# A change to a kernel

A Trainium2 kernel in raw Bass. Each change is traced through the code before it is run; then its result is given, and at the end why.

## The inputs

From the reference program:

~~~python
D_MODEL = 1024
BATCH = 1
SEQ = 512
DEPTH = 1
N_MIXERS = 2
N_META = 16
FOX_HEADS = 16
FOX_HEAD_DIM = D_MODEL // FOX_HEADS
FOX_Q_BLOCK = 128
HGRN_EXPAND = 128
HGRN_HEADS = D_MODEL // HGRN_EXPAND
HGRN_DK = HGRN_EXPAND
HGRN_DV = D_MODEL // HGRN_HEADS
HGRN_CHUNK = 64
FFN_HIDDEN = -(-8 * D_MODEL // (3 * 256)) * 256
N_FOX = (DEPTH + N_MIXERS - 1) // N_MIXERS
N_HGRN = DEPTH // N_MIXERS
EPS = 1e-6
GLA_HEADS = 4
GLA_DK = D_MODEL // 2 // GLA_HEADS
GLA_DV = D_MODEL // GLA_HEADS
GLA_GATE_RANK = 16
GLA_GATE_TAU = 16.0
GLA_CHUNK = 64
GLA_IN = 2 * GLA_HEADS * GLA_DK + GLA_HEADS * GLA_DV + GLA_GATE_RANK + GLA_HEADS * GLA_DV
MLA_HEADS = 8
MLA_NOPE = 128
MLA_ROPE = 64
MLA_V = D_MODEL // MLA_HEADS
MLA_Q_LORA = D_MODEL // 4
MLA_KV_LORA = D_MODEL // 8
MLA_IN = MLA_Q_LORA + MLA_KV_LORA + MLA_ROPE
MLA_SCALE = (MLA_NOPE + MLA_ROPE) ** -0.5
ROPE_THETA = 10000.0
Q_BLOCK = 128
MOE_GROUPS = 8
MOE_PER_GROUP = 8
MOE_EXPERTS = MOE_GROUPS * MOE_PER_GROUP
def setup_inputs(seed=0):
    out = dict(first_inputs(seed))
    for name, value in second_inputs(seed + 1).items():
        if name != "x":
            out[name + "_2"] = value
    return out
def setup_inputs(seed=0):
    import zlib
    import numpy as np
    out = dict(_drawn_inputs(seed))
    spreads = {}
    factors = {'attn_norm': 3.454, 'fox_q_norm': 5.936, 'fox_k_norm': 4.235, 'ffn_norm': 4.125}
    for name, (base, spread) in spreads.items():
        noise = np.random.default_rng([zlib.crc32(name.encode()), seed]).standard_normal(out[name].shape)
        drawn = base * np.exp(spread * noise) if base else spread * noise
        out[name] = __import__('jax').numpy.asarray(drawn.astype(out[name].dtype))
    for name, factor in factors.items():
        out[name] = (out[name] * factor).astype(out[name].dtype)
    return out
~~~

## The kernel

This version passes the check below. Parts that the changes do not touch are left out, as marked.

~~~python
from contextlib import ExitStack
import concourse.bass as bass
from concourse import mybir
F32 = mybir.dt.float32
F32R = mybir.dt.float32r
I32 = mybir.dt.int32
U32 = mybir.dt.uint32
ALU = mybir.AluOpType
ACT = mybir.ActivationFunctionType
AX = mybir.AxisListType.X
P = 128
EPS = 1e-6
NEG = -1e30
W_SLOTS = 2
CK_SLOTS = 4
# ... lines 16 to 21 left out
        self.eng, self.sem, self.n = eng, sem, 0
# ... lines 23 to 33 left out
def program(nc, x, meta_tokens, attn_norm, ffn_norm, final_norm, fox_w_in, fox_b_f, fox_q_norm, fox_k_norm,
            fox_w_out, ffn_w_in, ffn_w_out, attn_norm_2, ffn_norm_2, final_norm_2, gla_w_in, gla_w_gate,
            gla_b_gate, gla_out_norm, gla_w_o, moe_w_group, moe_w_expert, moe_w1, moe_w3, moe_w2, out):
    _, SEQ, D = x.shape
    META = meta_tokens.shape[0]
    T = SEQ // P
    KD = D // P
    HEADS = fox_b_f.shape[1]
    HD = D // HEADS
    PAIRS = HEADS // 2
    L = META + SEQ
    FH = ffn_w_out.shape[1]
    FT = FH // P
    GH = 4
# ... lines 48 to 62 left out
    assert (META, HD, GK, GV, KF) == (16, 64, 128, 256, 2) and KD == 8 and T == 4
    c_dram = nc.dram_tensor("c_dram", [HEADS, L], F32)
    with ExitStack() as ctx:
        def sb(name, cols, dt=F32):
            return ctx.enter_context(nc.sbuf_tensor(name, [P, cols], dt))
        def sem(name):
            return ctx.enter_context(nc.semaphore(name))
        ps = ctx.enter_context(nc.psum_tensor("ps", [P, 8 * 512], F32))
        def bank(b, n=1):
            return ps[:, b * 512:(b + n) * 512]
# ... lines 73 to 75 left out
        wring, wsplit = with_halves("wring", W_SLOTS * 4096 + CK_SLOTS * 1024, W_SLOTS * 4096, CK_SLOTS * 1024)
# ... lines 77 to 80 left out
        mkv = sb("mkv", 2 * D)
# ... lines 82 to 91 left out
        ident = sb("ident", P)
# ... lines 93 to 109 left out
        half = sb("half", 2 * GH)
        alrT = xn_t[:, 0:SEQ]
        reset = xn_t[:, SEQ:2 * SEQ]
        xres = xres_t[:, :].rearrange("p (t d) -> p t d", t=T)
        hT = wring[:, W_SLOTS * 4096:].rearrange("p (k s) -> p k s", k=KD)
        hTh = [hTr[:, k * SEQ:(k + 1) * SEQ] for k in range(KD)]
        xn = xn_t[:, :].rearrange("p (t d) -> p t d", t=T)
        hTm = arena[:, 3584:3584 + KD * META].rearrange("p (k s) -> p k s", k=KD)
        hTm_h, hTm_l = (hTm2[:, i * KD * META:(i + 1) * KD * META].rearrange("p (k s) -> p k s", k=KD) for i in range(2))
        qkvg = big[:, :].rearrange("p (t n) -> p t n", t=T)
        metax = big[0:META, 0:D]
        metan = big[0:META, D:2 * D]
        at = [0]
        def part(n):
            at[0] += n
            return arena[:, at[0] - n:at[0]]
        qa, ka = (part(SEQ).rearrange("p (t d) -> p t d", t=T) for _ in range(2))
        KTm = part(PAIRS * META)
        QT = [part(SEQ) for _ in range(2)]
        KT = [part(L) for _ in range(2)]
        assert at[0] <= 3328
        cT = KT[0][0:HEADS, :]
        tail = W_SLOTS * 4096
        KEYS = [META + P * (i + 1) for i in range(T)]
        CB = sum(KEYS)
        cbs = [arena[:, 3328:3328 + 2 * CB], wring[:, tail:tail + 2 * CB]]
        cb = [[v[:, 2 * sum(KEYS[i + 1:]):2 * sum(KEYS[i:])].rearrange("p (e s) -> p e s", e=2) for i in range(T)] for v in cbs]
        Pb = [[wring[:, 4096 + (2 * i + e) * L:4096 + (2 * i + e + 1) * L] for e in range(2)] for i in range(3)]
        prod_o = wring[:, 4096 + 6 * L:4096 + 6 * L + SEQ]
# ... lines 139 to 145 stand in the diff
        newton = arena[:, 4096:4096 + 9 * HEADS]
        gain_rows = arena[0:NGAIN, 0:P]
        fT = arena[:, 1536:1536 + SEQ]
        early_halves = [(arenar[:, a:a + 512], arenar[:, b:b + 512]) for a, b in ((0, 512), (1152, 2176), (3712, 4224))]
        sg = [arena[:, 0:512], arena[:, 512:1024]]
        prod = [arena[:, 1024:1536], arena[:, 1536:2048]]
        FA = FT // 4 * 2 + 2
        act_h = [bigr[:, f * SEQ:(f + 1) * SEQ] for f in range(FA)]
        act_l = [bigr[:, (FA + f) * SEQ:(FA + f + 1) * SEQ] for f in range(FA)]
        hTl_first = [bigr[:, (k // 2) * 4 * D + 3 * D + (k % 2) * SEQ:(k // 2) * 4 * D + 3 * D + (k % 2 + 1) * SEQ] for k in range(KD)]
        hTl_later = [bigr[:, 12288 + k * SEQ:12288 + (k + 1) * SEQ] for k in range(KD)]
        qT = big[:, 0:2048].rearrange("p (h s) -> p h s", h=GH)
        kT = big[:, 2048:4096].rearrange("p (h s) -> p h s", h=GH)
        gz = big[:, 4096:6144].rearrange("p (h s) -> p h s", h=GH)
        gg = big[:, 6144:8192].rearrange("p (h s) -> p h s", h=GH)
        gv = big[:, 8192:12288].rearrange("p (t n) -> p t n", t=T)
        gr = xn
        qiT, ksT = gz, gg
        kst = mkv[:, :].rearrange("p (h t d) -> p h t d", h=GH, t=T)
        tmp1, D1, D2 = (arena[:, 4096 + 512 * i:4608 + 512 * i] for i in range(3))
        Ex = [arena[:, 2048 + 512 * i:2560 + 512 * i] for i in range(4)]
# ... lines 167 to 187 left out
        s_cst = sem("constants_made")
        s_pool = sem("pool_self")
        s_ms = sem("mean_square_ready")
        s_pw = sem("root_taken")
        s_dve = sem("dve_self")
        s_act = sem("act_self")
        s_ss = sem("squares_summed")
        s_xn = sem("normed")
        s_tp = sem("transposed")
        s_tpA = sem("transposed_out_act")
        s_tpD = sem("transposed_out_dve")
        s_mB = sem("proj_done")
        s_eA = sem("proj_out_act")
        s_eD = sem("proj_out_dve")
        s_sqh = sem("head_squares")
        s_rs = sem("head_rstd")
        s_hr = sem("head_roots")
        s_lf = sem("forget_log")
        s_c = sem("decay_ready")
        s_cd = sem("decay_rows_stored")
        s_cb = [[sem(f"decay_rows_in_{i}_{t}") for t in range(T)] for i in range(2)]
# ... lines 209 to 214 stand in the diff
        s_sp = sem("last_keys_read")
        s_mx = sem("row_max_ready")
        s_exp = sem("probs_ready")
        s_pn = sem("probs_normed")
        s_T = sem("probs_transposed")
        s_ptA = sem("probsT_out_act")
        s_pv = sem("pv_done")
        s_prod = sem("attn_out_gated")
        s_ohi = sem("attn_out_high_half")
        s_olo = sem("attn_out_low_half")
        s_mO = sem("outproj_done")
        s_res = sem("residual_added")
        s_mH = sem("gate_up_done")
        s_silu = sem("silu_done")
        s_hid = sem("hidden_ready")
        s_x2 = sem("x2_ready")
        s_yg = sem("row_times_final_norm")
        s_mG = sem("gla_proj_done")
        s_gA = sem("gla_proj_out_act")
        s_gD = sem("gla_proj_out_dve")
        s_er = sem("gla_gate_silu")
# ... lines 236 to 306 left out
        def add_tile(name, cols, parts, release=None, ends=None, hold=None):
# ... lines 308 to 310 left out
            view = wring[:, slot * 4096:slot * 4096 + k * cols].rearrange("p (k n) -> p k n", k=k)
# ... lines 312 to 326 left out
        unitsB = []
        for name, j in (("k", 0), ("f", 0), ("k", 1), ("q", 0), ("q", 1), ("g", 0), ("g", 1), ("v", 0), ("v", 1)):
            c0 = {"q": 0, "k": D, "v": 2 * D, "g": 3 * D, "f": 4 * D}[name] + j * 512
            if name == "f":
                unitsB += [("f", 0, 0, "D"), ("ft", 0, 0, "D")]
                chunk_at["f0"] = len(chunks)
                chunks.append(("f0", None))
                released.append((s_mB, len(unitsB) - 1))
                tile_at["f0"], tile_ready["f0"] = fweights, (s_wf, 16)
            else:
                if (name, j) in META_EARLY:
                    unitsB.append((name, j, T, "A"))
                unitsB += [(name, j, t, "A" if name == "g" else "AD"[t % 2]) for t in range(T)]
                ends = (s_mB, len(unitsB))
                if (name, j) == ("k", 0):
                    unitsB.append((name, j, T, "A"))
                hold = (s_mB, len(unitsB)) if name in "kv" else None
                if (name, j) == ("v", 1):
                    v1_done, hold = hold, (s_olo, PAIRS)
                add_tile(f"{name}{j}", 512, [(0, KD, 0, W0[:, :, c0:c0 + 512])], ends=ends, hold=hold)
            if (name, j) == ("k", 1):
                unitsB.append(("c", 0, 0, "D"))
            elif (name, j) == ("q", 0):
                unitsB += [("ct", 0, 0, "D"), ("cm", 0, 0, "D")]
        first_of = {v[:2]: u for u, v in reversed(list(enumerate(unitsB)))}
        unit_of = {v[:3]: u for u, v in enumerate(unitsB)}
# ... lines 353 to 395 left out
        rtw = mkv[:, 0:KD * NR].rearrange("p (k n) -> p k n", k=KD)
# ... lines 397 to 410 left out
        for end in (wo_end, ffn_end, len(chunks)):
            last_together(end)
        def high_half(act, c):
# ... lines 414 to 421 left out
            if c == attn_end:
                act.wait_ge(s_qkt, 2 * PAIRS + 1)
                act.wait_ge(s_S, NS - T)
                act.wait_ge(s_mx, 2 * (NS - T))
            if c == attn_end + len(early_halves):
                act.wait_ge(s_pv, 2 * PAIRS)
                act.wait_ge(s_mx, 2 * NS)
            act.copy(hi, src).then_inc(s_hi, 1)
# ... lines 430 to 457 left out
        def row_bank(t, i):
            return bank(ROW_BANKS[t][i]).rearrange("p (k s) -> p k s", k=4)
        def read_done(h, c):
            if c == 0:
                return h + 1
            if c == NCH - 1:
                return c * GH + h + 1
            return GH + (c - 1) // 2 * 2 * GH + 2 * h + (c - 1) % 2 + 1
        def headbank(h):
            return 1 + h % 2 * 2
        def evacs(units, u):
            return sum(v[3] == units[u][3] for v in units[:u + 1])
        def tile_wait(pe, name):
            s, n = tile_ready[name]
            pe.wait_ge(s, n)
        NS = PAIRS * T
        OB, QB = 6, 7
        def sbank(s, e, a, b):
            if a >= 512:
                return bank((s % 2) * 2 + e)[:, a - 112:b - 112]
            return bank((1 - s % 2) * 2 + e)[:, a:b]
# ... lines 479 to 485 stand in the diff
            return s_ptA, 2 * s + e + 1
        block = ctx.enter_context(nc.Block())
        at13 = [big[:, 0:4096], big[:, 6144:10240], wring[:, 0:4096], wring[:, 4096:8192], big[:, 12288:16384], hT_t[:, :]]
        at2 = [big[:, 4096:6144], big[:, 10240:12288], wring[:, tail:tail + 2048], wring[:, tail + 2048:tail + 4096], mkv[:, :]]
        def w13_slot(i):
            return at13[i].rearrange("p (g k n) -> p g k n", g=2, k=KD)
        def w2_slot(i):
            return at2[i].rearrange("p (k n) -> p k n", k=KF)
        W1 = moe_w1[0].rearrange("e (p k) n -> e p (k n)", k=KD)
        W3 = moe_w3[0].rearrange("e (p k) n -> e p (k n)", k=KD)
        WW2 = moe_w2[0].rearrange("e (p k) n -> e p (k n)", k=KF)
        BUNCHES = EXPERTS // BUNCH
        R = BUNCH * C
        assert R == P and EXPERTS % BUNCH == 0
        HG, YG = P // 2, D // 4
        msg = [arena[:, i * HG:(i + 1) * HG] for i in range(2)]
        mhid = [arena[:, 128 + i * HG:128 + (i + 1) * HG] for i in range(2)]
        mhT = [arena[:, 256 + i * 64:256 + i * 64 + KF * C] for i in range(2)]
        place = arena[:, 384:384 + R]
        val, gate2, gate_more, vrel, vover, gates = (arena[:, 512 + i * 2 * T:512 + (i + 1) * 2 * T] for i in range(6))
        gatecol = arena[:, 560:560 + BUNCHES + 1]
# ... lines 507 to 525 left out
        E0, M = (fixed[:, i * T * R:(i + 1) * T * R].rearrange("p (t r) -> p t r", t=T) for i in range(2))
# ... lines 527 to 556 left out
        ei_u = sb("ei_u", 8 * T, U32)
        ovf_i = sb("ovf_i", SPILL + 1, I32)
        @block.sync
        def _(sp):
            for t in range(T):
                sp.dma_start(xres[:, t, :], x[0, t * P:(t + 1) * P, :]).then_inc(s_x[t], 16)
            def decay_rows(p, i):
                if p >= 2:
                    sp.wait_ge(s_mx, 2 * (T * (p - 2) + i + 1))
                rows = c_dram[2 * p:2 * p + 2, 0:KEYS[i]].unsqueeze(0).to_broadcast([P, 2, KEYS[i]])
                sp.dma_start(cb[p % 2][i], rows).then_inc(s_cb[p % 2][i], 16)
            for w, (slot, dmas, release) in enumerate(tiles):
                name = tile_names[w]
                if name == "g1":
                    sp.wait_ge(s_eD, evacs(unitsB, first_of["cm", 0]))
                    sp.dma_start(c_dram[:, :], cT).then_inc(s_cd, 16)
                elif name == "wo0":
                    sp.wait_ge(s_mB, first_of["f", 0] + 1)
                    sp.dma_start(gainrow[:, :], final_norm.rearrange("(a n) -> a n", a=1).to_broadcast([P, D])).then_inc(s_row, 16)
                    sp.wait_ge(s_cd, 16)
                    sp.wait_ge(s_hr, 3)
                    for i in range(T):
# ... lines 579 to 584 stand in the diff
                        decay_rows(s // T, s % T)
                if w >= W_SLOTS:
                    sp.wait_ge(*tiles[w - W_SLOTS][2])
                for dst, src in dmas:
                    if w == 0:
                        for k in range(0, KD, 4):
                            sp.dma_start(dst[:, k:k + 4, :], src[:, k:k + 4, :]).then_inc(s_w[slot] if k else s_first, 16)
                    else:
                        sp.dma_start(dst, src).then_inc(s_w[slot], 16)
                if w == 0:
                    sp.dma_start(fweights, W0[:, :, 4 * D + HEADS - C:4 * D + HEADS]).then_inc(s_wf, 16)
                if w == W_SLOTS - 1:
                    sp.dma_start(bf[:, :], fox_b_f.to_broadcast([P, HEADS])).then_inc(s_small, 16)
                    sp.dma_start(outn[:, :], gla_out_norm.to_broadcast([P, GV])).then_inc(s_small, 16)
                    sp.wait_ge(s_wz, 1)
                    for g in range(4):
                        sp.dma_start(wgate[g * C:g * C + RANK, :], gla_w_gate[0]).then_inc(s_small, 16)
            def gate_up_in(e, j, last=None):
                w13 = w13_slot(j)
                if last is not None:
                    sp.wait_ge(s_gu, last)
# ... lines 606 to 651 left out
        def _(act):
# ... lines 653 to 659 left out
            for i, v in enumerate((fox_q_norm, fox_k_norm)):
                for e in range(2):
                    act.dma_start(gain_rows[rows + i:rows + i + 1, e * HD:(e + 1) * HD], v).then_inc(s_gin, 16)
# ... lines 663 to 680 left out
                    before(c)
                    high_half(act, c)
            act.wait_ge(s_meta, 16)
            squares(0, T, metax, META)
            for t in range(T):
                act.wait_ge(s_x[t], 16)
                squares(0, t, xres[:, t, :])
            high_halves(0, 2, lambda c: None)
            act.wait_ge(s_gain, 2)
            tp_out(0, gcols[:, 0:KD])
            def headsq(n, src, rows=P):
                if n >= 2:
                    act.wait_ge(s_rs, n - 1)
                act.activation(scr[n % 2][0:rows, :], src, ACT.Square).then_inc(s_sqh, 1)
            def proj_out(tile):
                for u, (name, j, t, eng) in enumerate(unitsB):
                    if eng == "A" and (name, j) == tile:
                        act.wait_ge(s_mB, u + 1)
                        if name == "g":
                            act.activation(gateT[j * T + t], bank(u % 8), ACT.Sigmoid).then_inc(s_eA, 1)
                            continue
# ... lines 702 to 707 stand in the diff
                            act.copy(qkvg[:, t, o:o + 512], bank(u % 8)).then_inc(s_eA, 1)
            g_at = chunk_at["g0"]
            def before_chunk(c):
                for tile in (("k", 0), ("k", 1), ("q", 0), ("q", 1), ("g", 0), ("g", 1), ("v", 0)):
                    if chunk_at[f"{tile[0]}{tile[1]}"] + KD - 1 + CK_SLOTS == c:
                        proj_out(tile)
                if c == chunk_at["k1"] + KD - 1:
                    act.wait_ge(s_lf, 1)
                    act.activation(zt[:, :], zt[:, :], ACT.Exp).then_inc(s_lf, 1)
                    act.wait_ge(s_lf, 2)
                    act.activation(zt[:, :], zt[:, :], ACT.Ln, bias=1.0).then_inc(s_lf, 1)
                n = c - (g_at + CK_SLOTS)
                if n == 0:
                    act.wait_ge(s_eA, evacs(unitsB, first_of["q", 1] + 2))
                    act.wait_ge(s_eD, evacs(unitsB, first_of["q", 1] + 3))
                if 0 <= n < 2 * T:
                    headsq(n, qkvg[:, n % T, n // T * D:(n // T + 1) * D])
                elif n == 2 * T:
                    headsq(n, mkv[0:META, 0:D], META)
                if c == chunk_at["g1"] + KD - 1:
                    act.wait_ge(s_rs, 10)
                    act.activation(rsq[:, :], ssq[:, :], ACT.Ln).then_inc(s_hr, 1)
# ... lines 730 to 736 left out
            act.activation(KTm, bank(3)[:, 0:PAIRS * META], ACT.Copy, scale=kgain).then_inc(s_qkA, 1)
            def qk_out(p, i):
# ... lines 739 to 741 left out
                src = bank(QB if p else 1 + i)
                if i == 0:
                    act.activation(QT[p % 2], src, ACT.Copy, scale=qgain).then_inc(s_qkA, 1)
                else:
                    if p == 0:
                        act.wait_ge(s_qkA, 2)
                    act.copy(KT[p % 2][:, 0:META], KTm[:, p * META:(p + 1) * META])
                    act.activation(KT[p % 2][:, META:L], src, ACT.Copy, scale=kgain).then_inc(s_qkA, 1)
            def exps(s):
                n = META + P * (s % T + 1)
                for e in range(2):
                    act.wait_ge(s_mx, 2 * s + e + 1)
                    v = Pb[s % 3][e][:, 0:n]
                    act.activation(v, v, ACT.Exp, scale=-1.0, bias=mxn[:, 2 * s + e:2 * s + e + 1],
                                   accum_out=rsum[:, 2 * s + e:2 * s + e + 1]).then_inc(s_exp, 1)
            def pt_out(s):
                i = s % T
                q = slice(i % 2 * P, (i % 2 + 1) * P)
                if i % 2 == 0:
                    wait(act, s_pv, 2 * (s // T - 1) + i // 2 + 1)
                if s == 2:
                    act.wait_ge(s_stage, 4)
# ... lines 764 to 770 stand in the diff
                act.wait_ge(s_prod, p + 1)
                act.copy(hTh[p], prod_o).then_inc(s_ohi, 1)
            qk_out(0, 0)
            act.wait_ge(s_cd, 16)
            qk_out(0, 1)
            proj_out(("v", 1))
            exps(0)
            for s in range(NS):
                p, i = divmod(s, T)
                if s + 1 < NS:
                    exps(s + 1)
                if i == 2 and p:
                    out_high(p - 1)
                pt_out(s)
                if i < 2 and p + 1 < PAIRS:
                    qk_out(p + 1, i)
                if p == PAIRS - 1 and i == 0:
                    high_half(act, attn_end)
                if p == PAIRS - 1 and i == 2:
                    high_half(act, attn_end + 1)
                    high_half(act, attn_end + 2)
            out_high(PAIRS - 1)
# ... lines 793 to 840 left out
            def before_gla(c):
# ... lines 842 to 849 left out
                for h, (j, k) in enumerate(HEAD_AT):
                    if c == chunk_at[f"gr{j}"] - ffn_end + k + CK_SLOTS:
                        act.wait_ge(s_gU, 2 * h + 1)
                        act.copy(kst[:, h, :, :], bank(headbank(h)).rearrange("p (t d) -> p t d", t=T)).then_inc(s_kst, 1)
# ... lines 854 to 861 left out
            def rows_out(t):
                for i in range(2):
                    act.wait_ge(s_rt, 2 * t + i + 1)
                    act.copy(row_high(t, i), row_bank(t, i)).then_inc(s_rtA, 1)
# ... lines 866 to 880 left out
            def turned_out(t):
                if t == 3:
                    act.wait_ge(s_lg, 2)
                for i in range(2):
                    act.wait_ge(s_tt, 2 * t + i + 1)
                    act.copy(tile_turned(t)[:, 4 * i:4 * i + 4, :], bank(TURN_BANKS[t % 2][i]).rearrange("p (k s) -> p k s", k=4)).then_inc(s_tc, 1)
# ... lines 887 to 900 left out
            act.copy(cnt, bank(LOGIT_BANKS[1])[:, 2 * EXPERTS:3 * EXPERTS]).then_inc(s_cntc, 1)
            def tokens_out(g, n):
                act.wait_ge(s_G, g * 2 + n + 1)
                act.copy(G[:, n * 512:(n + 1) * 512], bank(n)).then_inc(s_Ge, 1)
            def xT_out(g, i, b):
                act.wait_ge(s_xTp, g * 2 + i + 1)
                act.copy(xeT[:, 4 * i:4 * i + 4, :].rearrange("p k r -> p (k r)"), bank(b)).then_inc(s_xT, 1)
            def placesT_out(g, i, b):
                act.wait_ge(s_ST, g + 1)
                act.copy(S4[i], bank(b)).then_inc(s_S4, 1)
# ... lines 911 to 915 left out
            def y_out(b, j, rows):
                act.wait_ge(s_my, b + 1)
                for n in range(2):
                    last = act.copy(rows[:, n * YG:(n + 1) * YG], bank(6 + j % 2)[n * C:(n + 1) * C, 0:YG])
# ... lines 920 to 1002 left out
        def _(pe):
            def transposes(n, ready, added=0):
                if added:
                    pe.wait_ge(s_res, added)
                for t in range(T):
                    pe.wait_ge(*ready(t))
                    for k in range(KD):
                        last = pe.transpose(bank(k)[:, t * P:(t + 1) * P], xn[:, t, k * P:(k + 1) * P], ident[:, :])
# ... lines 1011 to 1026 left out
            pe.transpose(bank(6)[:, 0:NGAIN], gain_rows, ident[0:NGAIN, 0:NGAIN]).then_inc(s_gT, 1)
            pe.wait_ge(s_xn, 1)
            for k in range(KD):
                last = pe.transpose(bank(7)[:, k * META:(k + 1) * META], metan[:, k * P:(k + 1) * P], ident[0:META, 0:META])
# ... lines 1031 to 1033 left out
            def free(units, u, sA, sD):
                if u >= 8:
                    v = u - 8
                    pe.wait_ge(sA if units[v][3] == "A" else sD, evacs(units, v))
# ... lines 1038 to 1068 left out
            def meta_rows(name, j):
                u = unit_of[name, j, T]
                free(unitsB, u, s_eA, s_eD)
                for k in range(KD):
                    for g in range(4):
                        last = pe.matmul(bank(u % 8)[32 * g:32 * g + META, 0:P], hTm[:, k, :], tile_at[f"{name}{j}"][:, k, g * P:(g + 1) * P],
                                         start=(k == 0), stop=(k == KD - 1), skip_group_check=True)
                last.then_inc(s_mB, 1)
            def forget_by_head():
# ... lines 1078 to 1080 left out
                free(unitsB, u, s_eA, s_eD)
                free(unitsB, u + 1, s_eA, s_eD)
# ... lines 1083 to 1086 left out
            def in_groups(o, w, hTl):
                for a in range(0, KD, 4):
                    for n, half in enumerate((hTl, hTh)):
                        for g in range(4):
                            last = pe.matmul(o[g * C:(g + 1) * C, :], w[:, a + g, :], half[a + g].bitcast(F32), start=(a == 0 and n == 0),
                                             stop=(a == 4 and n == 1), skip_group_check=True)
                return last
            def forget_by_token():
                u = first_of["ft", 0]
                pe.wait_ge(s_eD, evacs(unitsB, u - 1))
# ... lines 1097 to 1100 left out
            def cumulated():
                pe.wait_ge(s_lf, 4)
                u = first_of["c", 0]
                free(unitsB, u, s_eA, s_eD)
# ... lines 1105 to 1114 left out
            def decay_rows():
                u = first_of["ct", 0]
                pe.wait_ge(s_c, 1)
                free(unitsB, u, s_eA, s_eD)
                for t in range(T):
                    last = pe.transpose(bank(u % 8)[0:HEADS, t * P:(t + 1) * P], ncc[:, t * HEADS:(t + 1) * HEADS], ident[:, :])
                last.then_inc(s_mB, 1)
                free(unitsB, u + 1, s_eA, s_eD)
                pe.transpose(bank((u + 1) % 8)[0:HEADS, 0:META], ncc[0:META, T * HEADS:(T + 1) * HEADS],
                             ident[0:META, 0:META]).then_inc(s_mB, 1)
            def meta_keys():
                pe.wait_ge(s_kam, 1)
                pe.wait_ge(s_eA, evacs(unitsB, unit_of["v", 0, T - 2]))
                pe.wait_ge(s_eD, evacs(unitsB, unit_of["v", 0, T - 1]))
                for p in range(PAIRS):
                    last = pe.transpose(bank(3)[:, p * META:(p + 1) * META], mkv[0:META, p * P:(p + 1) * P], ident[0:META, 0:META])
                last.then_inc(s_qkt, 1)
            def qk(p, i):
# ... lines 1133 to 1137 left out
                b = bank(QB if p else 1 + i)
                for t in range(T):
                    last = pe.transpose(b[:, t * P:(t + 1) * P], (qa, ka)[i][:, t, :], ident[:, :])
                last.then_inc(s_qkt, 1)
            def scores(s):
# ... lines 1143 to 1145 left out
                    pe.wait_ge(s_qkA, 2 * p + 3)
                if s >= 2:
                    pe.wait_ge(s_mx, 2 * (s - 1))
                if i == 0 and p:
                    pe.wait_ge(s_sp, p)
                mid = [0, n - P * ((i + 1) // 2), min(n, 512)] if i else [0, n]
                todo = [(s, a, b) for a, b in zip(mid, mid[1:])] + ([(s + 1, 512, L)] if i == T - 2 else [])
                for r, a, b in todo:
                    for e in range(2):
                        d = slice(e * HD, (e + 1) * HD)
                        last = pe.matmul(sbank(r, e, a, b), QT[p % 2][d, r % T * P:(r % T + 1) * P], KT[p % 2][d, a:b], start=True, stop=True)
                last.then_inc(s_S, 1)
            def ptrans(s):
                i = s % T
                for e in range(2):
                    pe.wait_ge(s_pn, 2 * s + e + 1)
                    if s:
                        pe.wait_ge(*probsT_out(s - 1, e))
                    v = Pb[s % 3][e]
                    for j in range(i + 1):
                        last = pe.transpose(ptbank(e)[:, P * j:P * (j + 1)], v[:, META + P * j:META + P * (j + 1)], ident[:, :])
# ... lines 1167 to 1190 stand in the diff
                    cumulated()
                elif name == "ct":
                    decay_rows()
                elif name == "f":
                    forget_by_head()
                else:
                    project(unitsB, (name, j) == ("k", 0), name, j, 0, hTl_first, name != "g", s_eA, s_eD, s_mB)
                    if (name, j) == ("k", 0):
                        meta_rows(name, j)
            def banks_free(units, sA, sD):
                pe.wait_ge(sA, sum(v[3] == "A" for v in units))
                pe.wait_ge(sD, sum(v[3] == "D" for v in units))
            def early_sums(k):
                w = chunk("wo0", k)
                if k == 0:
                    pe.wait_ge(s_mx, 2 * NS)
                pe.wait_ge(s_olo, k + 1)
                for t in range(T):
                    last = three(bank(t), cut((hTh[k], hTl_first[k]), t * P, (t + 1) * P), w, k == 0, False)
                last.then_inc(s_ck, 1)
            pe.wait_ge(s_qkA, 3)
            scores(0)
            banks_free(unitsB, s_eA, s_eD)
            scores(1)
            for s in range(NS):
# ... lines 1216 to 1223 left out
                if i < 2 and p + 1 < PAIRS:
# ... lines 1225 to 1227 left out
            pv(PAIRS - 1, 1)
# ... lines 1229 to 1257 left out
            def attn_banks():
                pe.wait_ge(*probsT_out(NS - 1, 1))
                pe.wait_ge(s_prod, PAIRS)
# ... lines 1261 to 1263 left out
            def rows_turned(t):
# ... lines 1265 to 1269 left out
                for i in range(2):
                    for q in range(4):
                        k = 4 * i + q
                        last = pe.transpose(bank(ROW_BANKS[t][i])[:, q * P:(q + 1) * P], xn[:, t, k * P:(k + 1) * P], ident[:, :])
# ... lines 1274 to 1353 left out
            def head_units(h):
# ... lines 1355 to 1360 left out
                for t in range(T):
                    last = pe.transpose(bank(headbank(h))[:, t * P:(t + 1) * P], ksT[:, h, t * P:(t + 1) * P], ident[:, :])
# ... lines 1363 to 1367 left out
            for j in range(2):
                for k in range(KD):
                    w = chunk(f"gr{j}", k)
                    for t in range(T):
                        if k == 0 and j == 0:
                            pe.wait_ge(s_gD, evacs(unitsG, max(u for u, v in enumerate(unitsG) if v[:3] == ("v", 0, t))))
# ... lines 1374 to 1391 left out
            def in_tile(t):
                for h in range(GH):
                    if t >= 2:
                        pe.wait_ge(s_go, (t - 2) * GH + (h | 1) + 1)
                    last = pe.matmul(obank(h, t), atm[:, h, t, :], gv[:, t, h * GV:(h + 1) * GV], start=(h % 2 == 0), stop=False,
                                     skip_group_check=True)
                    if t == 0:
                        last.then_inc(s_in, 1)
            def from_states(cs):
                for h in range(GH):
                    for c in cs:
                        rows = slice(c % 2 * CH, (c % 2 + 1) * CH)
                        pe.wait_ge(s_S2, (c - 1) * GH + h + 1)
                        pe.matmul(obank(h, c // 2)[rows, :], qiT[:, h, c * CH:(c + 1) * CH], St[:, h, c % 2, :],
                                  start=False, stop=(c % 2 == 1), skip_group_check=True).then_inc(s_in, 1)
# ... lines 1407 to 1420 left out
            def turned(t):
                pe.wait_ge(s_res, 28 + t + 1)
                for i in range(2):
                    wait(pe, s_tc, 2 * (t - 2) + i + 1)
                    for q in range(4):
                        k = 4 * i + q
                        last = pe.transpose(bank(TURN_BANKS[t % 2][i])[:, q * P:(q + 1) * P], xres[:, t, k * P:(k + 1) * P], ident[:, :])
# ... lines 1428 to 1442 left out
            def added_up(p, parts):
                for i, (m, v, at) in enumerate(parts):
                    n = v.shape[1]
                    last = pe.matmul(bank(LOGIT_BANKS[p])[:, at * EXPERTS:(at + n) * EXPERTS].rearrange("p (t n) -> p t n", t=n), m[:, :], v,
                                     start=(i == 0 and at == 0), stop=(i == len(parts) - 1), skip_group_check=True)
# ... lines 1448 to 1467 left out
            def xT(g, i, b):
                pe.wait_ge(s_Ge, g * 2 + 2)
                v = G.rearrange("p (m k) -> p k m", k=KD)
                for k in range(4):
                    last = pe.transpose(bank(b)[:, k * R:(k + 1) * R], v[:, 4 * i + k, :], ident[:, :])
                last.then_inc(s_xTp, 1)
            def placesT(g, b):
                for t in range(T):
                    last = pe.transpose(bank(b)[:, t * P:(t + 1) * P], one_hots(g)[1][:, t, :], ident[:, :])
                last.then_inc(s_ST, 1)
            def gate_up(j, slot, r, ready):
                w13 = w13_slot(slot)
                o = bank(2 + j % 2)
                for k in range(KD):
# ... lines 1482 to 1484 left out
                    for i in range(4):
                        last = pe.matmul(o[i * C:(i + 1) * C, 0:2 * HG], xeT[:, k, r * C:(r + 1) * C], w[:, :, i // 2, :, i % 2],
                                         start=(k == 0), stop=(k == KD - 1), skip_group_check=True)
# ... lines 1488 to 1492 left out
            def hidden(j):
                for i in range(2):
                    r = slice(i * HG, (i + 1) * HG)
                    last = pe.matmul(bank(4)[r, 0:HG], mhid[j % 2], ident[:, r], start=True, stop=True, skip_group_check=True)
# ... lines 1497 to 1501 left out
            def down(j, slot):
                w2 = w2_slot(slot)
                for k in range(KF):
                    for n in range(4):
                        last = pe.matmul(bank(6 + j % 2)[n * C:(n + 1) * C, 0:YG], mhT[j % 2][:, k * C:(k + 1) * C], w2[:, k, n * YG:(n + 1) * YG],
                                         start=(k == 0), stop=(k == KF - 1), skip_group_check=True)
# ... lines 1508 to 1659 left out
                wait(pe, s_add, 8 * (BUNCHES - 1) + i - 1)
                pe.matmul(bank(n), gated_places[:, t * P:(t + 1) * P], Y[:, n * 512:(n + 1) * 512], start=True, stop=True).then_inc(s_cm, 1)
        @block.vector
        def _(dve):
            me = Count(dve, s_dve)
            roots = Count(dve, s_ms)
            def rms_scale(dst, src, n):
                roots.inc(dve.tensor_scalar(dst, src, 1.0 / n, EPS, ALU.mult, ALU.add))
                dve.wait_ge(s_pw, roots.n)
            def tp_out(n, gain):
                for k in range(KD):
                    dve.wait_ge(s_tpA, KD * n + k + 1)
                    lo = (hTl_later if n else hTl_first)[k]
                    if gain is not None:
                        dve.scalar_tensor_tensor(out=lo, in0=bank(k), scalar=gain[:, k:k + 1], in1=hTh[k], op0=ALU.mult,
                                                 op1=ALU.subtract).then_inc(s_tpD, 1)
                    else:
                        dve.tensor_tensor(lo, bank(k), hTh[k], ALU.subtract).then_inc(s_tpD, 1)
            def normed_tile(t, n_ss):
                dve.wait_ge(s_ss, n_ss)
                rms_scale(rstd[:, t:t + 1], ss[:, t:t + 1], D)
                dve.tensor_scalar(xn[:, t, :], xres[:, t, :], rstd[:, t:t + 1], None, ALU.mult).then_inc(s_xn, 1)
# ... lines 1682 to 1687 stand in the diff
            def root_of_tile(t):
                dve.wait_ge(s_ss, t + 2)
                root_of(rstd[:, t:t + 1], ss[:, t:t + 1])
            def scaled_tile(t):
                dve.wait_ge(s_pw, t + 2)
                dve.tensor_scalar(xn[:, t, :], xres[:, t, :], rstd[:, t:t + 1], None, ALU.mult).then_inc(s_xn, 1)
            dve.wait_ge(s_ss, 1)
            root_of(rstd[0:META, T:T + 1], ss[0:META, T:T + 1])
            root_of_tile(0)
            dve.wait_ge(s_pw, 1)
            dve.tensor_scalar(metan, metax, rstd[0:META, T:T + 1], None, ALU.mult).then_inc(s_xn, 1)
            root_of_tile(1)
            scaled_tile(0)
            dve.wait_ge(s_gT, 1)
            dve.tensor_copy(gcol[:, :], bank(6)[:, 0:NGAIN]).then_inc(s_gain, 1)
            dve.wait_ge(s_tp, 1)
            dve.wait_ge(s_gain, 1)
            dve.tensor_tensor(hTm, bank(7)[:, 0:KD * META].rearrange("p (k s) -> p k s", k=KD),
                              gcols[:, 0:KD].unsqueeze(2).to_broadcast([P, KD, META]), ALU.mult).then_inc(s_tpD, 1)
            root_of_tile(2)
            scaled_tile(1)
            root_of_tile(3)
            scaled_tile(2)
            dve.tensor_scalar(qgain, qgain, float(HD) ** -0.5, None, ALU.mult).then_inc(s_gain, 1)
# ... lines 1712 to 1718 left out
            dve.tensor_reduce(sel[:, :], ident[:, :].rearrange("p (g n) -> p n g", g=4)[:, C - H:C, :], AX, ALU.add).then_inc(s_sel, 1)
            for u, (name, j, t, eng) in enumerate(unitsB):
# ... lines 1721 to 1726 left out
                elif name == "ft":
# ... lines 1728 to 1731 left out
                    dve.wait_ge(s_eD, evacs(unitsB, u))
# ... lines 1733 to 1735 left out
                elif name == "c":
# ... lines 1737 to 1740 left out
                    dve.wait_ge(s_eD, evacs(unitsB, u))
                    dve.tensor_scalar(ncc[:, :], cc[:, :], -1.0, None, ALU.mult).then_inc(s_c, 1)
                elif name == "ct":
                    dve.wait_ge(s_c, 1)
                    dve.tensor_copy(cT[:, META:L], b[0:H, :]).then_inc(s_eD, 1)
                elif name == "cm":
                    dve.tensor_copy(cT[:, 0:META], b[0:H, 0:META]).then_inc(s_eD, 1)
                else:
                    o = {"q": 0, "k": D, "v": 2 * D}[name] + j * 512
                    dve.tensor_copy(qkvg[:, t, o:o + 512], b).then_inc(s_eD, 1)
                if (name, j, t) == ("q", 1, T - 1):
                    for n in range(9):
                        rows = P if n < 8 else META
                        dve.wait_ge(s_sqh, n + 1)
                        dve.tensor_reduce(ssq[0:rows, n * H:(n + 1) * H], scr[n % 2][0:rows, :].rearrange("p (h d) -> p h d", h=H),
                                          AX, ALU.add).then_inc(s_rs, 1)
                    dve.wait_ge(s_rs, 9)
                    dve.tensor_scalar(ssq[:, :], ssq[:, :], 1.0 / HD, EPS, ALU.mult, ALU.add).then_inc(s_rs, 1)
                    dve.wait_ge(s_hr, 2)
                    me.link(dve.tensor_tensor(newton, rsq[:, :], rsq[:, :], ALU.mult))
                    me.link(dve.tensor_tensor(newton, newton, ssq[:, :], ALU.mult))
# ... lines 1762 to 1767 stand in the diff
                cuts = ([(512, n)] if n > 512 else []) + [(0, min(n, 512))]
                dve.wait_ge(s_cbm, s + 1)
                dve.wait_ge(s_S, s + 1)
                if s >= 3:
                    dve.wait_ge(s_T, 2 * (s - 2))
                for m, (a, b) in enumerate(cuts):
                    for e in range(2):
                        x = 2 * s + e
                        bias = cb[p % 2][i][:, e, a:b]
                        last = m == len(cuts) - 1
                        col = mxn[:, x:x + 1] if last else mxn[:, 64 * (m + 1) + x:64 * (m + 1) + x + 1]
                        ins = dve.tensor_tensor_reduce(out=Pb[s % 3][e][:, a:b], in0=sbank(s, e, a, b), in1=bias, scale=-1.0,
                                                       scalar=mxn[:, 64 * m + x:64 * m + x + 1] if m else -NEG,
                                                       op0=ALU.add, op1=ALU.min, accum_out=col)
                        if last:
                            ins.then_inc(s_mx, 1)
                        elif a >= 512 and e:
                            ins.then_inc(s_sp, 1)
                        else:
                            me.inc(ins)
                    if a >= 512:
# ... lines 1789 to 1791 left out
            def normed_probs(s):
# ... lines 1793 to 1795 left out
                for e in range(2):
                    v = Pb[s % 3][e][:, 0:n]
                    dve.tensor_scalar(v, v, rinv[:, 2 * s + e:2 * s + e + 1], None, ALU.mult).then_inc(s_pn, 1)
            def gated(p):
# ... lines 1800 to 1802 left out
                dve.tensor_tensor(prod_o, bank(OB), gateT[p], ALU.mult).then_inc(s_prod, 1)
# ... lines 1804 to 1811 left out
            gated(PAIRS - 1)
# ... lines 1813 to 1916 left out
            dve.wait_ge(s_gA, evacs(unitsG, zl))
# ... lines 1918 to 2240 left out
        def _(pool):
            me = Count(pool, s_pool)
            me.inc(pool.memset(ident[:, :], 0.0))
# ... lines 2244 to 2248 left out
            me.inc(pool.memset(half[:, :], -0.5))
            me.wait()
            one_row = [[1, P]]
            me.inc(pool.affine_select(out=ident[:, :], in_=ident[:, :], compare_op=ALU.not_equal, fill=1.0, base=0,
# ... lines 2253 to 2266 left out
            def root(v):
                pool.wait_ge(s_ms, rooted.n + 1)
                rooted.inc(pool.tensor_tensor(v, v, half[0:v.shape[0], 0:v.shape[1]], ALU.pow))
# ... lines 2270 to 2281 left out
            def stage(p, i):
                if p:
                    pool.wait_ge(s_qkt, 2 * (p - 1) + i + 2)
                for t in range(T):
                    src = qkvg[:, t, i * D + p * P:i * D + (p + 1) * P].rearrange("p (e d) -> p e d", e=2)
                    last = pool.tensor_tensor((qa, ka)[i][:, t, :].rearrange("p (e d) -> p e d", e=2), src,
                                              (rq, rk_)[i][:, t, 2 * p:2 * p + 2].unsqueeze(2).to_broadcast([P, 2, HD]), ALU.mult)
# ... lines 2289 to 2304 left out
            mk = mkv[0:META, 0:D].rearrange("p (h d) -> p h d", h=H)
            pool.tensor_tensor(mk, mk, rsq[0:META, 8 * H:9 * H].unsqueeze(2).to_broadcast([META, H, HD]), ALU.mult).then_inc(s_kam, 1)
            low_halves(c + 6, attn_end)
            masked_rows(0)
            for p in range(PAIRS):
                if p + 1 < PAIRS:
# ... lines 2311 to 2313 left out
                if p == PAIRS - 1:
# ... lines 2315 to 2318 left out
            out_low(PAIRS - 1)
# ... lines 2320 to 2333 left out
            for h in range(GH):
                low_halves(ends[h - 1] if h else ffn_end + CK_SLOTS, ends[h])
                if h == 0:
                    pool.wait_ge(s_x2, T)
                    pool.dma_start(gainrow[:, :], ffn_norm_2.to_broadcast([P, D])).then_inc(s_row2, 16)
                    pool.wait_ge(s_gD, evacs(unitsG, kl))
# ... lines 2340 to 2389 left out
~~~

## The check

Each version is built for the chip and then run in the instruction-level simulator with its race detector on. The run must end, and the outputs must be finite and agree with the reference within bounds. A version can fail by a data race, a semaphore race, a deadlock, NaN or inf, wrong values, a read of memory that it has not written, or a refusal by the build. The simulator fills memory that was never written with NaN and refuses most reads of bytes that still belong to an earlier tile. The race detector takes semaphore waits and drains, with what follows from them, as order. Queue order serves between TensorE's matmuls and transposes, except in the row-tile case below; on another engine it does not order a compute instruction's write after an earlier compute instruction's read, whatever the distance. It also counts as data races, when nothing orders them, two engines on one PSUM bank and 32-partition quadrant, reads included; two matmuls from different row tiles of one tiling mode into one bank and quadrant; and two Pool instructions in which different Q7 cores both read or both write the same 16 partitions, the cores being counted from each operand's start partition. A wait on an engine's compute instruction covers its earlier compute instructions. Most reads of SBUF or PSUM bytes last written under another tensor's name are refused, padding included.

## Change 1, to the kernel above

~~~diff
--- before.py
+++ after.py
@@ -139,7 +139,10 @@
         at_pt = tail + 2 * CB
         PT_first = [wring[:, at_pt + e * SEQ:at_pt + (e + 1) * SEQ].rearrange("p (j q) -> p j q", j=2) for e in range(2)]
         PT_last = [qkvg[:, :, e * D:e * D + 2 * P] for e in range(2)]
-        PTm = [mkv[0:META, i * 4 * P:(i + 1) * 4 * P].rearrange("p (e q) -> p e q", e=2) for i in range(2)]
+        Pm = [wring[:, 4096 + 2 * i * L:4096 + 2 * (i + 1) * L].rearrange("p (e s) -> p e s", e=2)[:, :, 0:META] for i in range(3)]
+        PTm = [mkv[0:2 * META, i * 2 * P:(i + 1) * 2 * P] for i in range(2)]
+        mv = mkv[0:2 * META, D:2 * D]
+        mv_odd = mv.rearrange("r (p e d) -> r p e d", p=PAIRS, e=2)[:, :, 1, :]
         assert at_pt + 2 * SEQ <= W_SLOTS * 4096 + CK_SLOTS * 1024 and 3328 + 2 * CB <= 6144
         gateT = [xn_t[:, p * SEQ:(p + 1) * SEQ] for p in range(PAIRS)]
         scr = [arena[:, 4096:5120], arena[:, 5120:6144]]
@@ -209,6 +212,8 @@
         s_cbm = sem("decay_rows_masked")
         s_stage = sem("pair_staged")
         s_kam = sem("meta_keys_normed")
+        s_mvz = sem("meta_values_zeroed")
+        s_mvo = sem("meta_values_odd_heads_moved")
         s_qkt = sem("pair_transposed")
         s_qkA = sem("pair_qT_kT_ready")
         s_S = sem("scores_ready")
@@ -479,7 +484,7 @@
         def ptbank(e):
             return bank(4 + e)
         def ptmbank(i):
-            return bank(QB)[0:META, P:3 * P] if i >= 2 else ptbank(1)[0:META, 2 * P:4 * P]
+            return bank(QB)[0:2 * META, P:2 * P] if i >= 2 else ptbank(1)[0:2 * META, 2 * P:3 * P]
         def turned_probs(i, e):
             return (PT_first, PT_last)[i // 2][e]
         def probsT_out(s, e):
@@ -579,6 +584,8 @@
                         if i == T - 1:
                             sp.wait_ge(s_mB, unit_of["v", 1, T] + 1)
                         decay_rows(0, i)
+                    sp.wait_ge(s_eA, evacs(unitsB, unit_of["v", 1, T]))
+                    sp.dma_start(mv_odd[META:2 * META], mv_odd[0:META]).then_inc(s_mvo, 16)
                 elif name == "wo1":
                     sp.wait_ge(*v1_done)
                     for s in range(T, NS):
@@ -702,6 +709,8 @@
                         o = {"q": 0, "k": D, "v": 2 * D}[name] + j * 512
                         if t == T:
                             for g in range(4):
+                                if (name, g) == ("v", 0):
+                                    act.wait_ge(s_mvz, 1)
                                 last = act.copy(mkv[0:META, o - D + g * P:o - D + (g + 1) * P], bank(u % 8)[32 * g:32 * g + META, 0:P])
                             last.then_inc(s_eA, 1)
                         else:
@@ -764,7 +773,7 @@
                 for e in range(2):
                     act.wait_ge(s_T, 2 * s + e + 1)
                     if e:
-                        act.copy(PTm[i // 2][:, :, q], ptmbank(i).rearrange("p (e q) -> p e q", e=2))
+                        act.copy(PTm[i // 2][:, q], ptmbank(i))
                     act.copy(turned_probs(i, e)[:, 0:i + 1, q],
                              ptbank(e)[:, 0:P * (i + 1)].rearrange("p (j q) -> p j q", j=i + 1)).then_inc(s_ptA, 1)
             def out_high(p):
@@ -1167,24 +1176,23 @@
                     if e:
                         if i == 2:
                             pe.wait_ge(s_qkA, min(2 * p + 5, 2 * PAIRS + 1))
-                        for f in range(2):
-                            last = pe.transpose(ptmbank(i)[:, f * P:(f + 1) * P], Pb[s % 3][f][:, 0:META], ident[:, :])
+                        last = pe.transpose(ptmbank(i), Pm[s % 3], ident[:, :])
                     last.then_inc(s_T, 1)
             def pv(p, half):
                 i = 2 * half + 1
                 pe.wait_ge(*probsT_out(p * T + i, 1))
                 if half == 0 and p:
                     pe.wait_ge(s_prod, p)
-                for j in range(-1, i + 1):
+                if (p, half) == (0, 0):
+                    pe.wait_ge(s_mvz, 2)
+                pe.matmul(bank(OB)[:, (i - 1) * P:(i + 1) * P], mv[:, p * P:(p + 1) * P], PTm[half], start=True, stop=False,
+                          skip_group_check=True)
+                for j in range(i + 1):
                     for e in range(2):
                         h = 2 * p + e
                         o = bank(OB)[e * HD:(e + 1) * HD, (i - 1 if j < i else i) * P:(i + 1) * P]
-                        if j < 0:
-                            last = pe.matmul(o, mkv[0:META, D + h * HD:D + (h + 1) * HD], PTm[half][:, e, :], start=True, stop=False,
-                                             skip_group_check=True)
-                        else:
-                            last = pe.matmul(o, qkvg[:, j, 2 * D + h * HD:2 * D + (h + 1) * HD], turned_probs(i, e)[:, j, 0 if j < i else P:2 * P],
-                                             start=False, stop=(j == i), skip_group_check=True)
+                        last = pe.matmul(o, qkvg[:, j, 2 * D + h * HD:2 * D + (h + 1) * HD], turned_probs(i, e)[:, j, 0 if j < i else P:2 * P],
+                                         start=False, stop=(j == i), skip_group_check=True)
                 last.then_inc(s_pv, 1)
             for name, j in (("k", 0), ("f", 0), ("k", 1), ("c", 0), ("q", 0), ("ct", 0), ("q", 1), ("g", 0), ("g", 1), ("v", 0), ("v", 1)):
                 if name == "c":
@@ -1682,6 +1690,7 @@
             dve.memset(gain_rows, 1.0).then_inc(s_gz, 1)
             dve.memset(zf[:, :], 0.0).then_inc(s_gz, 1)
             dve.memset(wgate[:, :], 0.0).then_inc(s_wz, 1)
+            dve.memset(mv, 0.0).then_inc(s_mvz, 1)
             me.link(dve.memset(ssq[:, :], 1.0))
             def root_of(v, mean):
                 roots.inc(dve.tensor_scalar(v, mean, 1.0 / D, EPS, ALU.mult, ALU.add))
@@ -1762,6 +1771,8 @@
                     me.link(dve.tensor_scalar(newton, newton, -0.5, 1.5, ALU.mult, ALU.add))
                     dve.tensor_tensor(rsq[:, :], rsq[:, :], newton, ALU.mult).then_inc(s_hr, 1)
             dve.wait_ge(s_cst, 1)
+            dve.wait_ge(s_mvo, 16)
+            dve.memset(mv_odd[0:META], 0.0).then_inc(s_mvz, 1)
             def rowmax(s):
                 p, i = divmod(s, T)
                 n = META + P * (i + 1)
~~~

### Trace

**Step 1. Hunks in order.**
1. `Pm` is new: three [128, 2, 16] views of the probability buffers in `wring`. `PTm` becomes `mkv[0:32]`, 256 columns per half. `mv` is `mkv[0:32, D:2D]`, and `mv_odd` is its odd-head columns, [32, 8, 64].
2. Semaphores `s_mvz` and `s_mvo` are added.
3. `ptmbank` becomes [32, 128], in bank 7 columns 128:256 or bank 5 columns 256:384.
4. SP waits on `s_eA` before "wo0" and issues an SBUF-to-SBUF DMA within `mkv`.
5. ACT waits for `s_mvz` 1 before the copies of the meta values.
6. ACT copies `ptmbank(i)` to `PTm[i // 2][:, q]`.
7. PE does one transpose of `Pm` instead of two. `pv` does one K=32, M=128 matmul instead of two K=16, M=64 ones, after `s_mvz` 2.
8. DVE zeroes `mv` early.
9. DVE waits for `s_mvo` 16 and zeroes `mv_odd[0:META]`.

**Step 2. Do the views name the right bytes?**
`Pb[i][e]` starts at `4096 + (2 * i + e) * L`, with L = 528. `Pm[i]` starts at 4096 + 1056i and splits 1056 columns as (e s), so e=1 starts 528 later, which is `Pb[i][1]`. Columns 0:16 of each are the meta keys. The free order is e·16+m, so the transpose puts head 0 in partitions 0–15 and head 1 in 16–31.
`mv_odd` with (p e d) puts head 2p+e at column D + p·128 + e·64. The removed line used `D + h * HD`, the same column.

**Step 3. Is the merged product the same sum?**
After all writes, columns of an even head should hold values in rows 0–15 and zero in 16–31, and an odd head the reverse.
- The first memset clears all 32 rows.
- ACT writes rows 0–15 for all heads.
- The DMA copies the odd columns to rows 16–31.
- The second memset clears the odd columns of rows 0–15.

Even columns of rows 16–31 keep the zero of the first memset. So `mv[:, p*128:(p+1)*128]`, transposed, times `PTm[half]` gives output rows 0–63 from head 2p and rows 64–127 from head 2p+1. This equals the two removed products, and no byte of the 32 rows goes unwritten.

**Step 4. Are those four writes ordered?**
ACT runs `act.wait_ge(s_mvz, 1)` at g = 0 for "v", for j = 0 and j = 1, before any "v" copy. The last copy of the unit raises `s_eA`. SP waits for `evacs(unitsB, unit_of["v", 1, T])`. `proj_out` is called in the order k0, k1, q0, q1, g0, g1, v0, v1, the order of `unitsB`, and each A unit raises `s_eA` once, so the count covers both meta value units. The wait also carries the first memset, which writes rows 16–31 before the DMA does. DVE waits `s_mvo` 16, the full increment, which the Trainium skill's DMA page gives as the sign that all data landed; so the second memset comes after the DMA's reads. PE waits `s_mvz` 2 at `(p, half) == (0, 0)`, after which every later `pv` follows in its queue. The first `s_mvz` increment precedes the second through ACT, SP and `s_mvo`, so neither wait can be met by the wrong one.

**Step 5. Can the new waits close a circle?**
DVE's wait stands after the whole `unitsB` loop, so all D evacuations are already issued. SP's wait needs ACT's v1 meta copy, which follows `qk_out(0, 0)`, the `s_cd` wait and `qk_out(0, 1)`. `s_cd` comes from a DMA that SP issued at "g1", earlier. The two `qk_out` calls need PE's transposes and Pool's `stage`, which need `s_hr` from inside DVE's loop. PE's v1 meta unit needs the v1 tile, issued by SP before "wo0", and a bank freed by unit u−8. None of these needs a `rowmax` or anything SP issues after the wait. The decay-row DMAs of pair 0 are issued before it as well. ACT converts its first "wo" chunk (`attn_end`) only at the last pair. Parts of the Pool and PE order are left out; nothing printed feeds back. The chain goes one way.

**Step 6. First trips of `pt_out` and `pv`.**
s = 0: PE waits `s_pn` 1, transposes for e = 0, then waits `s_pn` 2 and transposes e = 1 and `Pm[0]`. Both heads are normed by then, since the `Pm` transpose stands under `if e:`. `s_T` 2 follows it, and ACT copies [32, 128] to columns 0:128 of `PTm[0]`.
s = 1 fills columns 128:256. `pv(0, 0)` waits for `probsT_out(1, 1)`, so all 32×256 are written.
s = 2, 3 fill `PTm[1]` for `pv(0, 1)`.
s = 4: `wait(act, s_pv, 2 * (s // T - 1) + i // 2 + 1)` gives 1, so the old reads of `PTm[0]` are over. s = 30 asks for 14, which is `pv(6, 1)`. Correct.

**Step 7. Does `PTm` meet the meta keys in `mkv`?**
Both halves occupy columns 0:512, under the keys at 0:1024. The keys are read by PE's `meta_keys`, earlier in PE's queue than `ptrans`, and ACT writes only after `s_T`. ACT's own earlier read, `headsq` of `mkv[0:META, 0:D]`, raises `s_sqh`, which DVE awaits on the path to `s_hr`, the roots, the staged pair and the scores. The order is carried. Later users of `mkv` (`rtw`, `kst`) need the end of PE's reads of the same columns as before; their own waits are partly left out.

**Step 8. PSUM.**
In bank 5, i ≤ 1 puts probabilities in columns 0:256 and the meta block in 256:384: no overlap. Bank 7, columns 128:256, lies inside the former 128:384, and the `s_qkA` wait at i = 2 remains. 32 partitions are quadrant 0, the quadrant 16 partitions already touched.
In bank 6, the one `start=True` clears the bits of the bank on four quadrants and writes columns (i−1)·128 to (i+1)·128. The later `start=False` matmuls fall within these columns and add. For half 1 the bits of half 0's columns are cleared but, by the Trainium skill's PSUM page, not the data; half 0 is complete by then. The reader `gated` is awaited through `s_prod` at half 0.
Row tiles: the first matmul takes 32 rows and the others 128, which are not two row tiles of one mode.

**Step 9. Legality.**
The matmul operands both start at partition 0 with 32 rows. The output is 256 fp32 in one bank. The transpose's input has two free dims, [528, 2] and [1, 16]; the SBUF page describes an operand as step and count pairs after dim 0, so the pattern can be encoded. Whether the builder's transpose accepts three dims is not printed. The memset and DMA patterns take partitions from dim 0 with a step of one row. SBUF does not grow.

**Step 10. Weighing.**
No race, uncovered read or wrong sum was found. The riskiest new access is the K=32 read of `mv`, rewritten by ACT, DMA and DVE; `pe.wait_ge(s_mvz, 2)` closes it, backed by `dve.wait_ge(s_mvo, 16)`. Remaining doubt lies in the builder's handling of the three-dim transpose input and in unprinted waits. The forecast is a pass.

Verdict before the run: it passes the check (chance of passing: 83 in 100).

### Result

The version was refused by the build.

~~~text
AssertionError: matmul: the stationary operand (lhsT) lowers to [[12288, 128], [528, 2], [1, 16]], which must be a [K, M] pattern with exactly one free dimension (got 3 dims including the partition dim); slice or rearrange lhsT so its free dims merge (the compiler back end: "RHS AP can only have one free dimension")
  line 2398, in kernel: program(nc, *args)
  line 1011, in program: @block.tensor
  line 1231, in _: ptrans(s)
  line 1179, in ptrans: last = pe.transpose(ptmbank(i), Pm[s % 3], ident[:, :])
~~~

## Trying a fix

The transpose takes `Pm[s % 3]` as its stationary operand. It lowers to [528, 2], [1, 16]: two heads, L = 528 columns apart, with META = 16 columns each. Two free dims cannot merge because 528 is not 16; a stationary operand may have one. Step 9 called the pattern encodable and left the builder's view open. The `Pm` line set this off, used by the merged transpose. A repair can lay the 32 probabilities side by side before PE reads them. Two separate transposes would put head 1 at partition 16, which is no tile position. DVE already multiplies these columns in `normed_probs`, so it can write them densely there. Columns from 4096 + 6L + SEQ = 7776 on, after `prod_o`, are likely free up to 8192. The other new stationary operand, `mv[:, p * P:(p + 1) * P]`, has one free dim.

~~~diff
--- before.py
+++ after.py
@@ -140,5 +140,7 @@
         PT_first = [wring[:, at_pt + e * SEQ:at_pt + (e + 1) * SEQ].rearrange("p (j q) -> p j q", j=2) for e in range(2)]
         PT_last = [qkvg[:, :, e * D:e * D + 2 * P] for e in range(2)]
-        Pm = [wring[:, 4096 + 2 * i * L:4096 + 2 * (i + 1) * L].rearrange("p (e s) -> p e s", e=2)[:, :, 0:META] for i in range(3)]
+        at_pm = 4096 + 6 * L + SEQ
+        Pm = [wring[:, at_pm + 2 * i * META:at_pm + 2 * (i + 1) * META] for i in range(3)]
+        assert at_pm + 6 * META <= W_SLOTS * 4096
         PTm = [mkv[0:2 * META, i * 2 * P:(i + 1) * 2 * P] for i in range(2)]
         mv = mkv[0:2 * META, D:2 * D]
@@ -1807,5 +1809,7 @@
                 for e in range(2):
                     v = Pb[s % 3][e][:, 0:n]
-                    dve.tensor_scalar(v, v, rinv[:, 2 * s + e:2 * s + e + 1], None, ALU.mult).then_inc(s_pn, 1)
+                    r = rinv[:, 2 * s + e:2 * s + e + 1]
+                    dve.tensor_scalar(Pm[s % 3][:, e * META:(e + 1) * META], v[:, 0:META], r, None, ALU.mult)
+                    dve.tensor_scalar(v[:, META:n], v[:, META:n], r, None, ALU.mult).then_inc(s_pn, 1)
             def gated(p):
                 dve.wait_ge(s_pv, 2 * (p + 1))
~~~

`Pm` now lowers to one run of 32 columns. `s_pn` on the second multiply covers the first. Before slot s % 3 is reused, `rowmax` waits for `s_T` of the transposes that read it. `s_S` orders the first write after PE's projections, and `s_olo` at PAIRS holds the "v1" slot until the reads end. The three buffers end at 7872, below 8192. An unprinted user of those columns, or a fault the refusal hid, remains the risk; a pass is likely. Chance of passing: 85 in 100.

The patched version passed the check.

The run confirms that a dense `Pm` cures the refusal and that the patched version passes the check; it was not run on a chip. The merged transpose and the K=32 product stay. The patch gives up 96 columns of `wring` and splits each multiply in `normed_probs` in two. That columns from 7776 on are free was a guess at left-out lines; the passing run raised no objection. No other printed place needs mending.

## Why change 1 failed

The deciding rule comes from the message: the stationary operand of a matmul must be a [K, M] pattern with exactly one free dimension. A transpose falls under it because the builder puts the transpose's input in the stationary place. Before the change, each transpose read `Pb[s % 3][f][:, 0:META]`, one contiguous run of one head, and so kept the rule.

On a chip. The build refuses this version, so no program exists and nothing reaches a chip.

The trace in hindsight. Step 9 went wrong. It computed the right pattern, then judged it by the general SBUF statement about step and count pairs: "so the pattern can be encoded". That statement covers operands in general and does not show that the stationary operand of a matmul may have several free dimensions. The step left the builder's answer open as "not printed", and step 10 forecast a pass over that doubt.

The printed code gave a warning: `Pm` was a new kind of operand, while the removed line transposed one head's contiguous columns at a time. The Trainium skill's TensorE page calls a transpose a matmul with the data as one operand, so the input had to be tested as a matmul operand. The exact rule came with the message.

The first run stopped at the build and so tested no ordering. The patched version passed with the new semaphores, the DMA and the merged product in place, and the run showed no second fault. On those points the deciding steps 3, 4 and 5 hold.

To carry over. When two PE transposes or matmuls are merged into one through a strided view, compute the [step, count] pairs of the input that becomes the stationary operand: its free dimensions must merge into one, meaning the outer step equals the inner step times the inner count.
